# A change to a kernel

A Trainium2 kernel in raw Bass. Each change is traced through the code before it is run; then its result is given, and at the end why.

## The inputs

From the reference program:

~~~python
D_MODEL = 1024
BATCH = 1
SEQ = 512
DEPTH = 2
HEAD_DIM = 64
A_HEADS = 8
A_KV_HEADS = 2
A_GROUP = A_HEADS // A_KV_HEADS
A_WINDOW = 128
A_BLOCK = 128
A_BAND_BLOCKS = 3
B_HEADS = 8
GRID_W = 64
B_MAX_ROWS = 8
B_WIN_C = 16
B_QBLOCK_C = 16
B_KBAND_C = 32
FFN_HIDDEN = -(-8 * D_MODEL // (3 * 256)) * 256
ROPE_THETA = 10000.0
EPS = 1e-6
NEG = -1e30
A_Q_W = A_HEADS * HEAD_DIM
A_KV_W = A_KV_HEADS * HEAD_DIM
B_W = B_HEADS * HEAD_DIM
IN_WIDTHS = [A_Q_W, A_KV_W, A_KV_W, B_W, B_W, B_W, D_MODEL, D_MODEL]
IN_COLS = sum(IN_WIDTHS)
IN_SPLITS = np.cumsum(IN_WIDTHS)[:-1].tolist()
RET_HEADS = 4
RET_HEAD_DIM = 128
RET_WIDTH = RET_HEADS * RET_HEAD_DIM
RET_CHUNK = 128
ROPE_BASE = 10000.0
HGRN_HEADS = 4
HGRN_HEAD_DIM = 128
HGRN_WIDTH = HGRN_HEADS * HGRN_HEAD_DIM
HGRN_CHUNK = 32
CONV_WIDTH = 512
CONV_KERNEL = 31
N_BRANCH = 3
D_FF = 2816
FFN_CONV_KERNEL = 3
ALPHA = (2.0 * DEPTH) ** 0.25
BETA = (8.0 * DEPTH) ** -0.25
LN_EPS = 1e-5
D_IN = sum(IN_SEGMENTS)
def setup_inputs(seed=0):
    out = dict(first_inputs(seed))
    for name, value in second_inputs(seed + 1).items():
        if name != "x":
            out[name + "_2"] = value
    return out
def setup_inputs(seed=0):
    import zlib
    import numpy as np
    out = dict(_drawn_inputs(seed))
    spreads = {}
    factors = {'attn_norm_g': 2.806,
     'q_norm_a': 8.0,
     'k_norm_a': 8.0,
     'sink_a': 8.0,
     'q_norm_b': 6.513,
     'k_norm_b': 6.383,
     'conv_ln_g_2': 2.845,
     'conv_ln_b_2': 2.936}
    for name, (base, spread) in spreads.items():
        noise = np.random.default_rng([zlib.crc32(name.encode()), seed]).standard_normal(out[name].shape)
        drawn = base * np.exp(spread * noise) if base else spread * noise
        out[name] = __import__('jax').numpy.asarray(drawn.astype(out[name].dtype))
    for name, factor in factors.items():
        out[name] = (out[name] * factor).astype(out[name].dtype)
    return out
~~~

## The kernel

This version passes the check below. Parts that the changes do not touch are left out, as marked.

~~~python
import collections
import itertools
import numpy as np
import concourse.bass as bass
from concourse import mybir
P = 128
SEQ = 512
TT = SEQ // P
D = 1024
DC = D // P
DEPTH = 2
PANEL = 2048
# ... lines 13 to 16 left out
EPS2 = 1e-5
# ... lines 18 to 50 left out
    def mark(self, eng, *names):
        self.count[eng] += 1
        for name in names:
            assert name not in self.found, name
            self.found[name] = (eng, self.count[eng])
        return self.sems[eng], 1
    def after(self, *name):
        if self.known is None:
            return self.sems["pe"], 1
        eng, count = self.known[name]
        return self.sems[eng], count
# ... lines 62 to 70 left out
class Schedule:
# ... lines 72 to 97 left out
    def bias(self, l, h):
        self.loads.append(("bias", (l, h), 0, None))
# ... lines 100 to 105 left out
        for _, job in cols:
# ... lines 107 to 123 left out
        for i, (cc, job) in enumerate(cols):
# ... lines 125 to 159 left out
def schedule_one():
# ... lines 161 to 181 left out
    for l in range(DEPTH):
# ... lines 183 to 201 left out
        def head_scale(c):
# ... lines 203 to 205 left out
            elif 5 < c < 14:
                s.add("scale", l, c)
# ... lines 208 to 266 left out
        def bias_pair(g):
            for h in (2 * g, 2 * g + 1):
                s.temp("bm", 2, ("bm", l, h))
                s.add("bias", l, h)
            if g < 7:
                load_bias_pair(g + 1)
        def load_bias_pair(g):
            for h in (2 * g, 2 * g + 1):
                s.temp("bias", 2, ("bias", l, h))
                s.bias(l, h)
# ... lines 277 to 317 left out
        n = ffn_stages(s, n, l, (lambda c: rms_chunk(s, l + 1, "attn", c)) if l + 1 < DEPTH else
                       (lambda c: s.add("lead", c)), ada_panel, root=lambda: rms_root(s, l, "ffn"))
# ... lines 320 to 353 left out
def taps_beside(group, free):
    kinds = [item[0] for item in group]
    if not kinds or kinds[0] == "orec":
# ... lines 357 to 382 left out
def ffn_stages(s, n, l, column, between=lambda: None, root=None, halfway=None):
    for part, (u0, nu) in enumerate(FFN_PARTS):
        for j in range(nu // 2):
# ... lines 386 to 388 left out
            if root and u0 + j == 0:
                root()
# ... lines 391 to 396 left out
            if root:
# ... lines 398 to 426 left out
def schedule_two():
# ... lines 428 to 444 left out
    for l in range(DEPTH):
# ... lines 446 to 449 left out
        def run(item):
            kind = item[0]
            if kind in ("vt2", "rscore", "oss", "level", "cross", "cmean", "css"):
# ... lines 453 to 460 left out
            if kind in ("oss", "css"):
# ... lines 462 to 479 left out
        def finish(branch, h):
            while any(item[2:4] == (branch, h) and item[0] not in ("orec", "oend") for group in chain for item in group):
                step()
        def follow(*groups):
            if chain and chain[-1][0][0] == "orec":
                orec, oend = chain.pop()
                groups = groups[:1] + (groups[1] + (orec,), groups[2], groups[3] + (oend,)) + groups[4:]
            chain.extend(groups)
        def evacuate(job):
# ... lines 489 to 501 left out
            if t in ("rg", "gg"):
# ... lines 503 to 511 left out
                follow(*first, (item("oss"),), (item("orec"), item("oend")))
                if (b, i) == ("h", 3):
                    orec, oend = chain.pop()
                    chain.extend(((orec,), (), (oend,)))
# ... lines 516 to 525 left out
        for i, (kind, a, b) in enumerate(heads + gates + closing):
# ... lines 527 to 623 left out
    def put(self, name, shape, dtype=F32, size=4):
        words = int(np.prod(shape[1:]))
        t = self.nc.alloc_sbuf_tensor_at(f"{name}_{self.tag}", shape, dtype, offset=self.at)
        self.at += (words * size + 31) // 32 * 32
        assert self.at <= self.end, (name, self.at, self.end)
        return t
# ... lines 630 to 651 left out
class Common:
    def __init__(self, nc, tag, s, steps, keep, mem, landed):
        self.nc, self.tag, self.s, self.steps, self.keep, self.landed = nc, tag, s, steps, keep, landed
# ... lines 655 to 661 left out
    def reuse(self, eng, name):
        prev = self.s.before(name)
        if prev is not None:
            eng.wait_ge(*self.steps.after("free", prev))
    def load_panels(self, sp, weights, load_bias=None, load_cond=None, load_ada=None, load_x=None, load_masks=None):
        for kind, src, words, n in self.s.loads:
# ... lines 668 to 671 left out
            if kind == "bias":
# ... lines 673 to 733 left out
    def out_of(self, job):
        return self.bank[self.s.bank(job)]
    def slot(self, ring, name):
        return self.s.tmp[ring].slot[name]
    def root(self, act, dve, job, rs, scale, eps):
        nc, steps = self.nc, self.steps
        tile = self.rs[self.slot("rs", rs)][:]
        if act is not None:
            self.reuse(act, rs)
            act.wait_ge(*steps.after(*job))
            nc.scalar.activation(tile, self.out_of(job)[:], ACT.Sqrt, bias=self.keep.eps[eps][:, 0:1],
                                 scale=scale).then_inc(*steps.mark("act", ("root",) + rs, ("free", job)))
        if dve is not None:
            dve.wait_ge(*steps.after("root", *rs))
            nc.vector.reciprocal(tile, tile).then_inc(*steps.mark("dve", ("recip",) + rs))
        return tile
def gate_stage(k, act, l, br, c):
    s, steps = k.s, k.steps
    job, sg = ("gate", l, br, c), ("sg", l, br, c)
# ... lines 753 to 758 left out
    job, sg, ym, mt = ("yp", l, br, c), ("sg", l, br, c), ("ym", l, c), ("mt", l, br, c)
# ... lines 760 to 789 left out
    C2 = 4058.0 / 2 ** 21
    C3 = float(TWO_PI - C1 - C2)
    MAGIC = 12582912.0
    ang, n, *rs = tmp
    if dve is not None:
        if 0 in parts:
            dve.wait_ge(*known_pos)
            nc.vector.tensor_copy(n, pos_i).then_inc(*steps.mark("dve", (name, "pos")))
            dve.wait_ge(*steps.after(name, "pos"))
            nc.vector.tensor_scalar(ang, n, inv, None, ALU.mult).then_inc(*steps.mark("dve", (name, "ang")))
            dve.wait_ge(*steps.after(name, "ang"))
        for f in parts:
            turn = (0.25, 0.0)[f]
            r = rs[f % len(rs)]
            if f == 1 and len(rs) == 1:
                dve.wait_ge(*steps.after(name, 0))
            nc.vector.tensor_scalar(n, ang, 1.0 / TWO_PI, turn, ALU.mult, ALU.add).then_inc(*steps.mark("dve", (name, f, 0)))
            dve.wait_ge(*steps.after(name, f, 0))
            nc.vector.tensor_scalar(n, n, MAGIC, None, ALU.add).then_inc(*steps.mark("dve", (name, f, 1)))
            dve.wait_ge(*steps.after(name, f, 1))
            nc.vector.tensor_scalar(n, n, MAGIC, None, ALU.subtract).then_inc(*steps.mark("dve", (name, f, 2)))
            dve.wait_ge(*steps.after(name, f, 2))
            nc.vector.scalar_tensor_tensor(out=r, in0=n, scalar=-C1, in1=ang, op0=ALU.mult, op1=ALU.add)\
                .then_inc(*steps.mark("dve", (name, f, 3)))
            dve.wait_ge(*steps.after(name, f, 3))
            nc.vector.scalar_tensor_tensor(out=r, in0=n, scalar=-C2, in1=r, op0=ALU.mult, op1=ALU.add)\
                .then_inc(*steps.mark("dve", (name, f, 4)))
            dve.wait_ge(*steps.after(name, f, 4))
            nc.vector.scalar_tensor_tensor(out=r, in0=n, scalar=-C3, in1=r, op0=ALU.mult, op1=ALU.add)\
                .then_inc(*steps.mark("dve", (name, f, 5)))
            dve.wait_ge(*steps.after(name, f, 5))
            shift = np.pi / 2 if f == 0 else 0.0
            nc.vector.tensor_scalar(r, r, shift, float(np.float32(3.1415925)), ALU.add, ALU.min)\
                .then_inc(*steps.mark("dve", (name, f, 6)))
            dve.wait_ge(*steps.after(name, f, 6))
            nc.vector.tensor_scalar(r, r, -float(np.float32(3.1415925)), None, ALU.max)\
                .then_inc(*steps.mark("dve", (name, f, 7)))
    if act is not None:
        for f, dst in enumerate((cos, sin)):
            act.wait_ge(*steps.after(name, f, 7))
            nc.scalar.activation(dst, rs[f % len(rs)], ACT.Sin).then_inc(*steps.mark("act", (name, f)))
class Keep:
    def __init__(self, nc, mem):
        mem.line()
        self.X = mem.put("X", [P, DC, SEQ])
        self.ident = mem.put("ident", [P, P])
# ... lines 836 to 841 stand in the diff
    s = schedule_one()
    with ExitStack() as ctx:
        def sem(name):
            return ctx.enter_context(nc.semaphore(name + "_1"))
        sems = {e: sem(e + "_steps") for e in ("pe", "act", "dve", "pool")}
        steps = Steps(sems, known)
        landed = [sem(f"panel_landed{i}") for i in range(RAW_SLOTS)]
        const_landed, rest_landed, gain_landed = sem("const_landed"), sem("rest_landed"), sem("gain_landed")
        mask_landed, pos_landed = sem("mask_landed"), sem("pos_landed")
        x_landed = [sem(f"x_landed{i}") for i in range(X_PARTS)]
        bias_landed = [sem(f"bias_landed{i}") for i in range(2)]
        cond_landed, ada_landed = sem("cond_landed"), [sem(f"ada_landed{i}") for i in range(2)]
        mem = io["mem"]("b1")
        keep = io["keep"]
        k = Common(nc, "b1", s, steps, keep, mem, landed)
        k.bank = banks
        bd64 = mem.put("bd64", [P, P])
        rot64 = mem.put("rot64", [P, P])
        vec = mem.put("vec", [P, DEPTH, NV1])
        bada = mem.put("bada", [P, DEPTH, 48])
        mx, nm, ns, den, es, rec = (mem.put(n, [P, 2, 2]) for n in ("mx", "nm", "ns", "den", "es", "rec"))
        mem.line()
        maskA, maskB = mem.put("maskA", [P, 5 * P]), mem.put("maskB", [P, 5 * P])
        cos, sin = mem.put("cos", [P, SEQ]), mem.put("sin", [P, SEQ])
        ulow = mem.at
        k.Uhi, k.Ulo = mem.put("Uhi", [P, DC, SEQ], R32), mem.put("Ulo", [P, DC, SEQ], R32)
        area = mem.at
        QA, KD, VA = mem.put("QA", [P, 4, SEQ]), mem.put("KD", [P, 2, SEQ]), mem.put("VA", [P, TT, P])
        past_a = mem.at
        k.sg = [mem.put(f"sg{i}", [P, SEQ]) for i in range(2)]
        ym7 = mem.put("ym7", [P, SEQ])
        area_b = mem.at
        QB, KB, VB = mem.put("QB", [P, 4, SEQ]), mem.put("KB", [P, 4, SEQ]), mem.put("VB", [P, TT, 4 * P])
        sc_at = mem.at
        sc = [mem.put(f"sc{i}", [P, 384]) for i in range(6)]
        bm_at = mem.at
        bm = [mem.put(f"bm{i}", [P, 5 * P]) for i in range(2)]
        rel = [mem.put(f"rel{i}", [P, 8, 48]) for i in range(2)]
        pt = [mem.put(f"pt{i}", [P, 384]) for i in range(4)]
        qa, RX, EQ = mem.put("qa", [P, SEQ]), mem.put("RX", [P, SEQ]), mem.put("EQ", [P, SEQ])
        k.rs = [qa, mem.put("rs", [P, SEQ])]
        def shared(name, start, count):
            m = mem.again(start, start + count * SEQ * 4)
            return [m.put(f"{name}{i}", [P, SEQ]) for i in range(count)]
        upper = 4 * SEQ * 4
        qn = shared("qn", ulow + upper, 4)
# ... lines 888 to 900 left out
        after, mark, slot, reuse = steps.after, steps.mark, k.slot, k.reuse
        X = keep.X
# ... lines 903 to 912 left out
        def invert(dve, l, c):
            r = k.rs[slot("rs", ("rs", l, c))][:]
            dve.wait_ge(*after("root", l, c))
            nc.vector.reciprocal(r, r).then_inc(*mark("dve", ("recip", l, c)))
            dve.wait_ge(*after("recip", l, c))
# ... lines 918 to 921 left out
        def _(sp):
            def load_bias(l, h):
                reuse(sp, ("bias", l, h))
# ... lines 925 to 930 left out
            def load_x(i):
                cs = slice(i * DC // X_PARTS, (i + 1) * DC // X_PARTS)
                sp.dma_start(X[:, cs], d["x"][:, cs]).then_inc(x_landed[i], 16)
                if i == X_PARTS - 1:
                    for dst, src in ((keep.ones[:], d["ones"]), (keep.eps[EPS1][:], d["eps1"])):
# ... lines 936 to 994 left out
        def _(act):
            for dst, src in ((pos_i[:], d["pos1"].partition_broadcast(P)), (invt[:], d["inv64"])):
                act.dma_start(dst, src).then_inc(pos_landed, 16)
            rest = ((keep.ident[:], d["ident"]), (bd64[:], d["bd64"]), (rot64[:], d["rot64"]),
                    (bada[:], d["bada"]), (keep.eps[EPS2][:], d["eps2"]))
# ... lines 1000 to 1003 left out
            for kind, *a in s.items:
# ... lines 1005 to 1022 left out
                elif kind == "rstd":
# ... lines 1024 to 1029 left out
                    nc.scalar.activation(RX[:], k.out_of(("ss", l, w))[:], ACT.Sqrt, bias=keep.eps[EPS1][:, 0:1],
                                         scale=1.0 / D).then_inc(*mark("act", ("norm", l, w), ("free", ("ss", l, w))))
                elif kind == "h":
# ... lines 1033 to 1037 left out
                    nc.scalar.activation(k.Hhi[:, c], X[:, c], ACT.Identity,
                                         scale=vcol(l, "attn_g" if w == "attn" else "ffn_g", c))\
                        .then_inc(*mark("act", ("hi", "h", l, w, c)))
                elif kind == "evz":
# ... lines 1042 to 1056 left out
                    nc.scalar.activation(qn[slot("qn", ("qn", l, c))][:], z, ACT.Identity, scale=g)\
                        .then_inc(*mark("act", ("qn", l, c), ("free", ("z", l, c))))
                elif kind == "ss":
# ... lines 1060 to 1062 left out
                    nc.scalar.activation(rs, rs, ACT.Sqrt).then_inc(*mark("act", ("root", l, c)))
                elif kind == "soft":
# ... lines 1065 to 1072 left out
                    for j, h in enumerate(heads):
                        p = scores_of(l, h, t)
                        nc.scalar.activation(p, p, ACT.Exp, bias=nm[:, i % 2, j:j + 1],
# ... lines 1076 to 1119 left out
        def _(dve):
            for kind, *a in s.items:
# ... lines 1122 to 1181 left out
                elif kind == "scale":
# ... lines 1183 to 1189 left out
                elif kind == "rope":
# ... lines 1191 to 1207 left out
                    else:
                        for i, (g, half) in enumerate(((0, 0), (0, 1), (1, 0), (1, 1))):
                            src = slice(64 * g, 64 * g + 64)
                            names = [("qk", l, c), ("free", ("rs", l, c)), ("free", ("t2", l, c))] if i == 3 else [("kd", l, i)]
                            nc.vector.tensor_tensor(KD[64 * half:64 * half + 64, g], v[src], r[src], ALU.mult)\
# ... lines 1213 to 1219 left out
                elif kind == "bias":
# ... lines 1221 to 1224 left out
                    for i, (lo, nk, at) in enumerate(((0, 48, P), (16, 16, 0), (16, 16, 4 * P))):
                        names = [("bm", l, h), ("free", ("bias", l, h))] if i == 2 else [("bmp", l, h, i)]
# ... lines 1227 to 1289 left out
                elif kind == "ada":
# ... lines 1291 to 1296 left out
                    for j in (2 * i, 2 * i + 1):
                        w = ada[i % 2][:, j % 2]
                        nc.vector.tensor_tensor_reduce(w, w, cond[:], 1.0, bada[:, l, j:j + 1], ALU.mult, ALU.add,
                                                       keep.mod[:, l, j:j + 1]).then_inc(*mark("dve", ("mod", l, j)))
# ... lines 1301 to 1342 left out
        def _(pe):
            seen = set()
            for kind, *a in s.items:
# ... lines 1346 to 1349 left out
                elif kind == "rstd":
# ... lines 1351 to 1355 left out
                    nc.tensor.matmul(k.out_of(("ss", l, w))[:], keep.ones[:], qa[:], start=True, stop=True)\
# ... lines 1357 to 1369 left out
                elif kind == "vt":
# ... lines 1371 to 1373 left out
                    for t in range(TT):
                        mm = nc.tensor.transpose(k.out_of(("vt", l, c))[:, ktile(t)], vf[slot("vf", ("vf", l, c))][:, ktile(t)],
                                                 keep.ident[:])
                    mm.then_inc(*mark("pe", ("vt", l, c), ("free", ("vf", l, c))))
                elif kind == "score":
# ... lines 1379 to 1391 left out
                    for run in runs:
                        n = len(run) * P
                        for h in heads:
                            Q, K, c, kc = (QA, KD, h // 2, h // 4) if i < HALF else (QB, KB, (h - 8) // 2, (h - 8) // 2)
                            half = slice(64 * (h % 2), 64 * (h % 2) + 64)
                            mm = nc.tensor.matmul(k.out_of(("score", l, h, t))[:, at:at + n], Q[half, c, ktile(t)],
                                                  K[half, kc, run[0] * P:run[0] * P + n], start=True, stop=True)
# ... lines 1399 to 1401 left out
                elif kind == "tp":
                    l, i = a
                    heads, t = pair(i)
                    for h in heads:
# ... lines 1406 to 1408 left out
                        for j in range(len(token_tiles(t)[0])):
                            mm = nc.tensor.transpose(k.out_of(("tp", l, h, t))[:, ktile(j)], p[:, ktile(j)], keep.ident[:])
# ... lines 1411 to 1433 left out
def block_two(nc, io, known, banks, ctx):
# ... lines 1435 to 1441 left out
    mem, keep, d, end = io["mem"]("b2"), io["keep"], io["dram"], io["end"]
    k = Common(nc, "b2", s, steps, keep, mem, landed)
# ... lines 1444 to 1471 left out
    k.rs = [mem.put(f"rs{i}", [P, SEQ]) for i in range(2)]
# ... lines 1473 to 1498 left out
    after, mark, slot, reuse = steps.after, steps.mark, k.slot, k.reuse
    cq = vf[0]
    X, nv, act_e, ng, nt = keep.X, nc.vector, nc.scalar, nc.gpsimd, nc.tensor
# ... lines 1502 to 1504 left out
    def buf(name):
        return ring[name[0]][slot(name[0], name)][:]
# ... lines 1507 to 1509 left out
    def modcol(l, j):
        return keep.mod[:, l, j:j + 1]
# ... lines 1512 to 1517 left out
        return ap.rearrange("p (b two l) -> p b two l", two=2, l=L)
    tl_at, at = {}, 0
    for L in LEVELS[1:] + (128,):
        tl_at[L] = at
        at += SEQ // L
    def totals(l, h, L):
        return buf(("FT", l, "h", h)) if L == 1 else TL[:, tl_at[L]:tl_at[L] + SEQ // L]
    def at_col(j):
        return (0, 512, 896, 1152)[j]
    def residual(l, w, c):
        if l == 0 and w == "mix":
            nv.tensor_scalar(X[:, c], X[:, c], ALPHA, None, ALU.mult).then_inc(*mark("dve", ("scaled", l, w, c)))
        else:
            by = (l, "mix") if w == "ffn" else (l - 1, "ffn")
            nv.tensor_scalar(X[:, c], X[:, c], normed(*by, 2, c), normed(*by, 3, c), ALU.mult, ALU.add)\
                .then_inc(*mark("dve", ("scaled", l, w, c)))
    def shift_column(dve, ready, l, w, c):
        dve.wait_ge(*after(*ready))
        dve.wait_ge(*after("mh", l, w))
        names = [("free", ("mh", l, w))] if c == DC - 1 else []
        nv.scalar_tensor_tensor(out=X[:, c], in0=k.out_of(("mh", l, w))[:], scalar=-2.0 / D, in1=X[:, c],
                                op0=ALU.mult, op1=ALU.add).then_inc(*mark("dve", ("xs", l, w, c), *names))
    def sp_lead(sp, n):
        kind, src, words, panel = s.lead_loads[n]
        sp.dma_start(k.raw[panel % RAW_SLOTS][:, 0:words], d["w2"][src, :, 0:words]).then_inc(landed[panel % RAW_SLOTS], 16)
    def sp_work(sp):
        loads = [(vec[:], d["vec2"]), (invt[:], d["inv128"]), (pos_i[:], d["pos2"].partition_broadcast(P)),
                 (center[:], d["center"])]
        assert len(loads) == NCONST2
        for dst, src in loads:
            sp.dma_start(dst, src).then_inc(const_landed, 16)
        k.load_panels(sp, d["w2"])
        for c in range(DC):
            sp.wait_ge(*after("xn", DEPTH - 1, "ffn", c))
            sp.dma_start(d["out"][:, c], X[:, c]).then_inc(out_landed, 16)
        sp.wait_ge(out_landed, 16 * DC)
    def pool_work(pool):
        for kind, *a in s.items:
            if kind == "tables":
                l = a[0]
                if l > 0:
                    pool.wait_ge(*after("xc", l - 1, "mix", DC - 1))
                pool.dma_start(decay[:], d["decay"]).then_inc(table_landed, 16)
                pool.dma_start(level[:], d["level"]).then_inc(table_landed, 16)
            elif kind == "pad":
                l = a[0]
# ... lines 1564 to 1569 stand in the diff
                if c > 1:
                    pool.wait_ge(*after("sx", l, w, c - 1))
                ng.tensor_tensor(sx[:], X[:, 0] if c == 1 else sx[:], X[:, c], ALU.add)\
                    .then_inc(*mark("pool", ("sx", l, w, c)))
            elif kind == "lnsq" and 0 < a[2] < 6:
                l, w, c = a
                i = SQUARED.index(c)
                pool.wait_ge(*after("lsq", l, w, c))
                if i == 1:
                    pool.wait_ge(*after("lsq", l, w, 0))
                else:
                    pool.wait_ge(*after("qa", l, w, SQUARED[i - 1]))
                if c == 5:
                    ng.tensor_tensor(xa[:], X[:, 4], X[:, 5], ALU.add).then_inc(*mark("pool", ("xa", l, w)))
                ng.tensor_tensor(qa[:], qa[:], buf(("lsq", l, w, c)), ALU.add)\
                    .then_inc(*mark("pool", ("qa", l, w, c), ("free", ("lsq", l, w, c))))
            elif kind == "lnend":
                l, w = a
                pool.wait_ge(*after("ms", l, w))
                for c in range(1, DC - 1):
                    ng.tensor_tensor(X[:, c], X[:, c], msb[:], ALU.subtract).then_inc(*mark("pool", ("xm", l, w, c)))
            elif kind == "rrot":
                l, b, h, t = a
                q = buf(("qf", l, t, h))
                if l == 0 and h == 0 and t == "rq":
# ... lines 1595 to 1600 stand in the diff
                split_stage(k, pool, "pool", ON[:], k.Uhi[:, c], k.Ulo[:, c], None, ("y", l, c, "split"),
                            ("on", l, b, h))
            elif kind == "csum":
                l = a[0]
                name = ("sq", l, "c", "sum")
                reuse(pool, name)
                pool.wait_ge(*after("cv", l, 0, CONV_K - 1))
                pool.wait_ge(*after("cv", l, 1, CONV_K - 1))
                ng.tensor_tensor(buf(name), acc[:, 0], acc[:, 1], ALU.add).then_inc(*mark("pool", ("csum", l, 1)))
                pool.wait_ge(*after("cv", l, 2, CONV_K - 1))
                pool.wait_ge(*after("csum", l, 1))
                ng.tensor_tensor(buf(name), buf(name), acc[:, 2], ALU.add).then_inc(*mark("pool", ("csum", l, 2)))
            elif kind == "csq":
                l = a[0]
                pool.wait_ge(*after("free", ("vf", l, "gi", 2)))
                for c in (1, 2):
                    pool.wait_ge(*after("sq", l, "c", c))
                    if c == 1:
                        pool.wait_ge(*after("sq", l, "c", 0))
                    else:
                        pool.wait_ge(*after("sqsum", l, 1))
                    names = [("sqsum", l, c), ("free", ("sq", l, "c", c))]
                    ng.tensor_tensor(cq[:], buf(("sq", l, "c", 0)) if c == 1 else cq[:], buf(("sq", l, "c", c)), ALU.add)\
                        .then_inc(*mark("pool", *names, *([("free", ("sq", l, "c", 0))] if c == 1 else [])))
            elif kind == "cfin":
                l, c = a
                split_stage(k, pool, "pool", acc[:, c], k.Uhi[:, 8 + c], k.Ulo[:, 8 + c], None,
                            ("y", l, 8 + c, "split"), ("acc", l, c))
            elif kind == "evmix":
                mix_stage(k, pool, "pool", a[0], a[1], 2, a[2])
            elif kind == "evfu":
                l, part, c = a
                u = c - FFN_PARTS[part][0]
                split_stage(k, pool, "pool", buf(("fv", l, c)), k.Uhi[:, u], k.Ulo[:, u], None, ("u", l, c),
                            ("fv", l, c))
    def act_work(act, items):
        for kind, *a in items:
            if kind == "round":
                k.split_hi(act, *a)
            elif kind == "h":
                l, w, c = a
                act_e.activation(k.Hhi[:, c], X[:, c], ACT.Identity, bias=modcol(l, c), scale=modcol(l, 8 + c))\
                    .then_inc(*mark("act", ("hi", "h", l, w, c)))
            elif kind == "sines":
                act.wait_ge(const_landed, 16 * NCONST2)
                act.wait_ge(*after("lbdiff"))
                act_e.activation(lb[:, 1], lb[:, 1], ACT.Sigmoid).then_inc(*mark("act", ("lb1",)))
                act_e.activation(oml[:, 1], oml[:, 1], ACT.Sigmoid, scale=-1.0).then_inc(*mark("act", ("oml1",)))
                build_tables(nc, None, act, steps, "tab2", None, None, [t[:] for t in tab_tmp], cos[:], sin[:], None)
            elif kind == "evp":
# ... lines 1651 to 1653 left out
                if t == "ca":
                    act.wait_ge(*after("pad", l))
                    act_e.activation(Up[:, i, PAD:], z, ACT.Copy).then_inc(*mark("act", ("ca", l, i), ("free", job)))
                elif t == "gf":
                    ft, rk = ("FT", l, "h", i), ("RK", l, "h", i)
                    if l == 1 and i == 0:
                        act.wait_ge(*after("oml1"))
                    reuse(act, ft)
                    act_e.activation(buf(ft), z, ACT.Sigmoid).then_inc(*mark("act", ("f sig", l, i)))
                    reuse(act, rk)
                    act_e.activation(buf(rk), z, ACT.Sigmoid, scale=-1.0)\
                        .then_inc(*mark("act", ("k sig", l, i), ("free", job)))
                    act.wait_ge(*after("f sig", l, i))
                    act_e.activation(buf(ft), buf(ft), ACT.Identity, bias=lb[:, l, i:i + 1], scale=oml[:, l, i:i + 1])\
                        .then_inc(*mark("act", ft))
                    act.wait_ge(*after("k sig", l, i))
                    act_e.activation(buf(rk), buf(rk), ACT.Copy, scale=oml[:, l, i:i + 1]).then_inc(*mark("act", rk))
                elif t in ("rq", "rk"):
                    qf_, qr_ = ("qf", l, t, i), ("qr", l, t, i)
                    half = P // 2
                    reuse(act, qr_)
                    act_e.activation(buf(qr_)[0:half], z[half:P], ACT.Copy, scale=-1.0)\
                        .then_inc(*mark("act", ("qr low", l, t, i)))
                    act_e.activation(buf(qr_)[half:P], z[0:half], ACT.Copy).then_inc(*mark("act", qr_))
                    reuse(act, qf_)
                    act_e.activation(buf(qf_), z, ACT.Copy).then_inc(*mark("act", qf_, ("free", job)))
                elif t in ("rv", "gi"):
                    name = ("vf", l, t, i)
                    reuse(act, name)
                    act_e.activation(buf(name), z, ACT.Copy).then_inc(*mark("act", name, ("free", job)))
                else:
                    names = [("st", l, t, i)] + ([("free", job)] if t == "cb" else [])
                    reuse(act, ("st", l, t, i))
                    act_e.activation(buf(("st", l, t, i)), z, ACT.Sigmoid).then_inc(*mark("act", *names))
            elif kind == "vt2":
                l, b, h = a
                act.wait_ge(*after("vt2", l, b, h))
                reuse(act, ("VV", l, b, h))
                act_e.activation(buf(("VV", l, b, h)), k.out_of(("vt2", l, b, h))[:], ACT.Copy)\
                    .then_inc(*mark("act", ("VV", l, b, h), ("free", ("vt2", l, b, h))))
            elif kind in ("rpv", "hpv"):
                l, b, h = a
                job = (kind, l, b, h)
                reuse(act, ("on", l, b, h))
                act.wait_ge(*after(*job))
                reuse(act, ("sq", l, b, h))
                act_e.activation(buf(("sq", l, b, h)), k.out_of(job)[:], ACT.Square)\
                    .then_inc(*mark("act", ("sq", l, b, h)))
# ... lines 1702 to 1708 stand in the diff
                split_stage(k, act, "act", ON[:], k.Uhi[:, c], k.Ulo[:, c], ("on3", l, b, h),
                            ("y", l, c, "split"), None)
            elif kind == "csq":
                l = a[0]
                for c in range(4):
                    act.wait_ge(*after("cc", l, c))
                    reuse(act, ("sq", l, "c", c))
                    act_e.activation(buf(("sq", l, "c", c)), acc[:, c], ACT.Square)\
                        .then_inc(*mark("act", ("sq", l, "c", c)))
            elif kind == "css":
                l = a[0]
                k.root(act, None, ("css", l), ("rs", l), 1.0 / SEQ, EPS2)
            elif kind == "cfin":
                l, c = a
                act.wait_ge(*after("cf1", l, c))
                reuse(act, ("st", l, "cfin", c))
                act_e.activation(buf(("st", l, "cfin", c)), acc[:, c], ACT.Sigmoid, bias=vcol(l, "conv_beta", c))\
                    .then_inc(*mark("act", ("st", l, "cfin", c)))
                if c % 2 == 1:
                    for c in (c - 1, c):
                        split_stage(k, act, "act", acc[:, c], k.Uhi[:, 8 + c], k.Ulo[:, 8 + c], ("cf3", l, c),
                                    ("y", l, 8 + c, "split"), None)
            elif kind == "evgate":
                gate_stage(k, act, *a)
            elif kind == "evmix":
                if a[1:] == [2, 0]:
                    for c in (7, 11):
                        act.wait_ge(*after("y", a[0], c, "split"))
                mix_stage(k, act, "act", a[0], a[1], 2, a[2])
            elif kind == "lnsq":
                l, w, c = a
                dst = qa[:] if c == 0 else buf(("lsq", l, w, c))
                if c > 0:
                    reuse(act, ("lsq", l, w, c))
                act.wait_ge(*after("xc", l, w, c))
                act_e.activation(dst, X[:, c], ACT.Square).then_inc(*mark("act", ("lsq", l, w, c)))
                if c == 6:
                    i = 2 * l + (w == "ffn")
                    act_e.activation(idle_root[:, i:i + 1], keep.eps[EPS2][:, 0:1], ACT.Sqrt)\
                        .then_inc(*mark("act", ("root table", l, w)))
            elif kind == "lnend":
                l, w = a
                mn, rs = k.out_of(("mn", l, w))[:], ("rs", l, w)
                act.wait_ge(*after("mn", l, w))
                act_e.activation(m2[:], mn, ACT.Square, scale=1.0 / D).then_inc(*mark("act", ("m2", l, w)))
                act_e.activation(msb[:], mn, ACT.Copy, scale=1.0 / D).then_inc(*mark("act", ("ms", l, w), ("free", ("mn", l, w))))
                act.wait_ge(*after("var", l, w))
                act_e.activation(buf(rs), buf(rs), ACT.Sqrt, bias=keep.eps[EPS2][:, 0:1])\
                    .then_inc(*mark("act", ("root", l, w)))
            elif kind == "lnx":
                l, w, c, to = a
                act.wait_ge(*after("xr", l, w, c))
                if to:
                    act_e.activation(k.Hhi[:, c], X[:, c], ACT.Identity, bias=normed(l, w, 1, c),
                                     scale=normed(l, w, 0, c)).then_inc(*mark("act", ("hi", "h", *to, c)))
                    reuse(act, ("hf", *to, c))
                    act_e.activation(buf(("hf", *to, c)), X[:, c], ACT.Identity, bias=normed(l, w, 1, c),
                                     scale=normed(l, w, 0, c)).then_inc(*mark("act", ("hf", *to, c)))
                else:
                    act_e.activation(X[:, c], X[:, c], ACT.Identity, bias=vcol(l, "ln2_b", c),
                                     scale=vcol(l, "ln2_g", c)).then_inc(*mark("act", ("xn", l, w, c)))
            elif kind == "evfg" or kind == "evfu":
# ... lines 1771 to 1774 left out
                act_e.activation(buf(dst), k.out_of(job)[:], ACT.Identity, bias=vcol(l, "fconv_b", ch),
                                 scale=vcol(l, "fconv_w", 3 * ch + 2)).then_inc(*mark("act", dst))
                if kind == "evfg":
                    act.wait_ge(*after("ft", l, "fa", c, 0))
                    reuse(act, ("fs", l, c))
                    act_e.activation(buf(("fs", l, c)), buf(dst), ACT.Sigmoid).then_inc(*mark("act", ("fs", l, c)))
# ... lines 1781 to 1784 left out
    def dve_work(dve, items):
        for kind, *a in items:
            if kind == "rest":
                k.split_lo(dve, *a)
            elif kind == "setup":
# ... lines 1790 to 1797 left out
                for (l, w), (j, ln, to, m) in NORMS.items():
                    g, b = (vec[:, l, V2[ln + x]:V2[ln + x] + 8] for x in ("_g", "_b"))
                    scale, shift = keep.mod[:, to, m + 8:m + 16], keep.mod[:, to, m:m + 8]
                    nv.tensor_tensor(coef[:, j, 0], g, scale, ALU.mult).then_inc(*mark("dve", ("coef", j, 0)))
                    nv.tensor_tensor(coef[:, j, 1], b, scale, ALU.mult).then_inc(*mark("dve", ("coef", j, 1)))
# ... lines 1803 to 1854 left out
                    nv.scalar_tensor_tensor(out=acc[:, c], in0=k.out_of(("cmean", l))[:], scalar=-1.0 / SEQ,
                                            in1=acc[:, c], op0=ALU.mult, op1=ALU.add).then_inc(*mark("dve", *names))
            elif kind == "css":
                k.root(None, dve, ("css", a[0]), ("rs", a[0]), 1.0 / SEQ, EPS2)
            elif kind == "cfin":
                l, c = a
                dve.wait_ge(*after("recip", "rs", l))
                names = [("cf1", l, c)] + ([("free", ("rs", l))] if c == 3 else [])
                nv.scalar_tensor_tensor(out=acc[:, c], in0=acc[:, c], scalar=vcol(l, "conv_g", c), in1=buf(("rs", l)),
                                        op0=ALU.mult, op1=ALU.mult).then_inc(*mark("dve", *names))
                if c % 2 == 1:
                    for c in (c - 1, c):
                        dve.wait_ge(*after("st", l, "cfin", c))
                        nv.scalar_tensor_tensor(out=acc[:, c], in0=acc[:, c], scalar=vcol(l, "conv_beta", c),
                                                in1=buf(("st", l, "cfin", c)), op0=ALU.add, op1=ALU.mult)\
                            .then_inc(*mark("dve", ("cf3", l, c), ("free", ("st", l, "cfin", c))))
            elif kind == "rrot":
                l, b, h, t = a
                name = ("RQ" if t == "rq" else "RK", l, b, h)
                u, v = buf(("qf", l, t, h)), buf(("qr", l, t, h))
                if l == 0 and h == 0 and t == "rq":
                    dve.wait_ge(*after("tab2", 1))
                dve.wait_ge(*after("qr", l, t, h))
                nv.tensor_tensor(v, v, sin[:], ALU.mult).then_inc(*mark("dve", ("q sin", l, t, h)))
                dve.wait_ge(*after("q cos", l, t, h))
                dve.wait_ge(*after("q sin", l, t, h))
                reuse(dve, name)
                nv.tensor_tensor(buf(name), u, v, ALU.add)\
                    .then_inc(*mark("dve", name, ("free", ("qr", l, t, h)), ("free", ("qf", l, t, h))))
            elif kind == "rscore":
                l, b, h, j = a
                n = SEQ - j * P
                if j == 0:
                    reuse(dve, ("at", l, b, h))
                    if h == 0:
                        dve.wait_ge(table_landed, 32 * (l + 1))
                dve.wait_ge(*after("rscore", l, b, h, j))
                nv.tensor_tensor(AT[:, at_col(j):at_col(j) + n], k.out_of(("rscore", l, b, h, j))[:, 0:n],
                                 decay[:, h, 0:n], ALU.mult)\
                    .then_inc(*mark("dve", ("at", l, b, h, j), ("free", ("rscore", l, b, h, j))))
            elif kind == "oss":
                l, b, h = a
                dve.wait_ge(*after("on", l, b, h))
                dve.wait_ge(*after("GG", l, b, h))
                dve.wait_ge(*after("oss", l, b, h))
# ... lines 1900 to 1908 stand in the diff
                dve.wait_ge(*after("on2", l, b, h))
                dve.wait_ge(*after("recip", *rs))
                nv.tensor_tensor(ON[:], ON[:], buf(rs), ALU.mult)\
                    .then_inc(*mark("dve", ("on3", l, b, h), ("free", rs)))
            elif kind == "level" or kind == "cross":
                l, b, h, i = a
                job = (kind, l, b, h, i)
                q, kk = buf(("RQ", l, b, h)), buf(("RK", l, b, h))
                out = k.out_of(job)[:]
                dve.wait_ge(*after(*job))
                if kind == "level" and i == 0:
                    dve.wait_ge(*after("FT", l, b, h))
                    nv.tensor_tensor(q, q, buf(("FT", l, b, h)), ALU.mult).then_inc(*mark("dve", ("lv", l, h, 1)))
                    reuse(dve, ("at", l, b, h))
                    v = "p (t n) -> p t n"
                    nv.tensor_tensor(AT[:, 0:SEQ].rearrange(v, t=TT), out.rearrange(v, t=TT),
                                     keep.ident[:].unsqueeze(1).to_broadcast([P, TT, P]), ALU.mult)\
                        .then_inc(*mark("dve", ("al", l, h, 0), ("free", job)))
                    continue
                L = LEVELS[i - 1] if kind == "level" else (128, 256)[i]
                if L < 256:
                    tot = totals(l, h, L).rearrange("p (b two) -> p b two", two=2)
                    nb = SEQ // (2 * L)
                    q4, k4 = halves(q, L), halves(kk, L)
                    if L > 1:
                        dve.wait_ge(*after("tl", l, h, L))
                    dve.wait_ge(*after("lv", l, h, L))
                    nv.tensor_tensor(q4[:, :, 1], q4[:, :, 1], tot[:, :, 0:1].to_broadcast([P, nb, L]), ALU.mult)\
                        .then_inc(*mark("dve", ("lq", l, h, L)))
                    nv.tensor_tensor(k4[:, :, 0], k4[:, :, 0], tot[:, :, 1:2].to_broadcast([P, nb, L]), ALU.mult)\
                        .then_inc(*mark("dve", ("lv", l, h, 2 * L)))
                if kind == "level":
                    if h == 0 and i == 1:
                        dve.wait_ge(table_landed, 32 * (l + 1))
                    dve.wait_ge(*after("al", l, h, i - 1))
                    v = "p (t n) -> p t n"
                    nv.copy_predicated(AT[:, 0:SEQ].rearrange(v, t=TT),
                                       level[:, i - 1].unsqueeze(1).to_broadcast([P, TT, P]),
                                       out.rearrange(v, t=TT))\
                        .then_inc(*mark("dve", ("al", l, h, i), ("free", job)))
                else:
                    n, to = ((256, 512), (512, 768))[i]
                    names = [("ax", l, h, i), ("free", job)]
                    if i == 1:
                        names += [("free", ("FT", l, b, h))]
# ... lines 1954 to 1997 left out
            elif kind == "lnend":
# ... lines 1999 to 2008 left out
                dve.wait_ge(*after("root", l, w))
                nv.reciprocal(buf(rs), buf(rs)).then_inc(*mark("dve", ("recip", l, w)))
            elif kind == "lnx":
                l, w, c, to = a
                if c == 0:
                    dve.wait_ge(*after("recip", l, w))
# ... lines 2015 to 2018 left out
                nv.tensor_tensor(X[:, c], X[:, c], buf(("rs", l, w)), ALU.mult).then_inc(*mark("dve", *names))
# ... lines 2020 to 2045 left out
    def pe_work(pe):
        seen = set()
        for kind, *a in s.items:
# ... lines 2049 to 2051 left out
            elif kind == "vt2":
# ... lines 2053 to 2058 left out
                for t in range(TT):
                    if b == "r":
                        mm = nt.matmul(k.out_of(job)[:, tile(t)], buf(v)[:, tile(t)], center[:], start=True, stop=True)
                    else:
                        mm = nt.transpose(k.out_of(job)[:, tile(t)], buf(v)[:, tile(t)], keep.ident[:])
# ... lines 2064 to 2082 left out
            elif kind == "oss":
# ... lines 2084 to 2086 left out
                nt.matmul(k.out_of(job)[:], keep.ones[:], buf(("sq", l, b, h)), start=True, stop=True)\
# ... lines 2088 to 2125 left out
            elif kind == "cmean":
# ... lines 2127 to 2130 left out
                nt.matmul(k.out_of(job)[:], keep.ones[:], buf(sum_), start=True, stop=False)\
                    .then_inc(*mark("pe", ("free", sum_)))
                pe.wait_ge(*after("cv", l, 3, CONV_K - 1))
                nt.matmul(k.out_of(job)[:], keep.ones[:], acc[:, 3], start=False, stop=True).then_inc(*mark("pe", job))
            elif kind == "css":
# ... lines 2136 to 2139 left out
                nt.matmul(k.out_of(job)[:], keep.ones[:], cq[:], start=True, stop=False)
                pe.wait_ge(*after(*sq))
                nt.matmul(k.out_of(job)[:], keep.ones[:], buf(sq), start=False, stop=True)\
                    .then_inc(*mark("pe", job, ("free", sq)))
            elif kind == "lnhalf":
# ... lines 2145 to 2147 left out
                nt.matmul(k.out_of(("mh", l, w))[:], keep.ones[:], sx[:], start=True, stop=True)\
                    .then_inc(*mark("pe", ("mh", l, w)))
            elif kind == "lngather":
# ... lines 2151 to 2155 left out
                nt.matmul(k.out_of(mn)[:], keep.ones[:], xa[:], start=True, stop=False, skip_group_check=True)
                pe.wait_ge(*after("qa", l, w, 5))
                nt.matmul(k.out_of(ss)[:], keep.ones[:], qa[:], start=True, stop=False, skip_group_check=True)
            elif kind == "lnsix":
                l, w = a
                pe.wait_ge(*after("xc", l, w, 6))
                nt.matmul(k.out_of(("mn", l, w))[:], keep.ones[:], X[:, 6], start=False, stop=False,
                          skip_group_check=True)
                pe.wait_ge(*after("lsq", l, w, 6))
                nt.matmul(k.out_of(("ss", l, w))[:], keep.ones[:], buf(("lsq", l, w, 6)), start=False, stop=False,
                          skip_group_check=True).then_inc(*mark("pe", ("free", ("lsq", l, w, 6))))
            elif kind == "lnend":
# ... lines 2168 to 2170 left out
                nt.matmul(k.out_of(mn)[:], keep.ones[:], X[:, 7], start=False, stop=True, skip_group_check=True)\
                    .then_inc(*mark("pe", mn))
                pe.wait_ge(*after("lsq", l, w, 7))
                nt.matmul(k.out_of(ss)[:], keep.ones[:], buf(("lsq", l, w, 7)), start=False, stop=True,
# ... lines 2175 to 2194 left out
def constants():
# ... lines 2196 to 2198 left out
    def rotation(half):
        m = np.zeros((P, P), np.float32)
        for p in range(P):
            if p % (2 * half) < half:
                m[p + half, p] = -1.0
            else:
                m[p - half, p] = 1.0
        return m
    center = (np.eye(P) - 1.0 / P).astype(np.float32)
    def inv(half):
        f = np.power(np.float32(10000.0), -np.arange(half, dtype=np.float32) / np.float32(half)).astype(np.float32)
        return np.tile(f, P // half)[:, None].copy()
# ... lines 2211 to 2223 left out
    return dict(ident=ident, ones=ones, bd64=bd64, rot64=rotation(32), center=center, inv64=inv(32),
                inv128=inv(64), maskA=maskA, maskB=maskB, decay=decay.astype(np.float32),
                level=level.astype(np.int32), eps1=np.full((P, 1), EPS1, np.float32),
                eps2=np.full((P, 1), EPS2, np.float32))
# ... lines 2228 to 2258 left out
        for kind, u, v in sum(mixer_panels(), []):
# ... lines 2260 to 2294 left out
def program(nc, arrays, known):
# ... lines 2296 to 2298 left out
    low = Map(nc, "keep", start, end)
    keep = Keep(nc, low)
    io = dict(dram=d, keep=keep, end=end, mem=lambda tag: Map(nc, tag, low.at, end))
# ... lines 2302 to 2319 left out
~~~

## The check

Each version is built for the chip and then run in the instruction-level simulator with its race detector on. The run must end, and the outputs must be finite and agree with the reference within bounds. A version can fail by a data race, a semaphore race, a deadlock, NaN or inf, wrong values, a read of memory that it has not written, or a refusal by the build. The simulator fills memory that was never written with NaN and refuses most reads of bytes that still belong to an earlier tile.

## Change 1, to the kernel above

~~~diff
--- before.py
+++ after.py
@@ -836,6 +836,7 @@
         self.ones = mem.put("ones", [P, P])
         self.mod = mem.put("mod", [P, DEPTH, 48])
         self.eps = {EPS1: mem.put("eps1", [P, 1]), EPS2: mem.put("eps2", [P, 1])}
+        self.half = mem.put("half", [P, 1])
         mem.line()
 def block_one(nc, io, known, banks, two):
     from contextlib import ExitStack
@@ -1564,6 +1565,8 @@
                 if l > 0:
                     pool.wait_ge(*after("xr", l - 1, "ffn", DC - 1))
                 ng.memset(Up[:, :, 0:PAD], 0.0).then_inc(*mark("pool", ("pad", l)))
+                if l == 0:
+                    ng.memset(keep.half[:], -0.5).then_inc(*mark("pool", ("half",)))
             elif kind in ("evout", "evdown") and 1 <= a[-1] <= 3 and (kind == "evout" or a[1] == len(FFN_PARTS) - 1):
                 l, w, c = a[0], "mix" if kind == "evout" else "ffn", a[-1]
                 pool.wait_ge(*after("x", l, w, c))
@@ -1595,6 +1598,11 @@
                     pool.wait_ge(*after("tab2", 0))
                 pool.wait_ge(*after("qf", l, t, h))
                 ng.tensor_tensor(q, q, cos[:], ALU.mult).then_inc(*mark("pool", ("q cos", l, t, h)))
+            elif kind == "orec":
+                rs = ("rs", *a)
+                pool.wait_ge(*after("root", *rs))
+                pool.wait_ge(*after("half"))
+                ng.tensor_tensor(buf(rs), buf(rs), keep.half[:, 0:1].to_broadcast([P, SEQ]), ALU.pow).then_inc(*mark("pool", ("recip",) + rs))
             elif kind == "oend":
                 l, b, h = a
                 c = h + (4 if b == "h" else 0)
@@ -1702,7 +1710,11 @@
                 act_e.activation(ON[:], k.out_of(job)[:], ACT.Copy).then_inc(*mark("act", ("on", l, b, h), ("free", job)))
             elif kind == "oss":
                 l, b, h = a
-                k.root(act, None, ("oss", l, b, h), ("rs", l, b, h), 1.0 / P, EPS2)
+                job, rs = ("oss", l, b, h), ("rs", l, b, h)
+                reuse(act, rs)
+                act.wait_ge(*after(*job))
+                act_e.activation(buf(rs), k.out_of(job)[:], ACT.Identity, bias=keep.eps[EPS2][:, 0:1], scale=1.0 / P)\
+                    .then_inc(*mark("act", ("root",) + rs, ("free", job)))
             elif kind == "oend":
                 l, b, h = a
                 c = h + (4 if b == "h" else 0)
@@ -1900,9 +1912,6 @@
                 nv.scalar_tensor_tensor(out=ON[:], in0=ON[:], scalar=vcol(l, "ret_g" if b == "r" else "hgrn_g", h),
                                         in1=buf(("GG", l, b, h)), op0=ALU.mult, op1=ALU.mult)\
                     .then_inc(*mark("dve", ("on2", l, b, h), ("free", ("GG", l, b, h))))
-            elif kind == "orec":
-                l, b, h = a
-                k.root(None, dve, ("oss", l, b, h), ("rs", l, b, h), 1.0 / P, EPS2)
             elif kind == "oend":
                 l, b, h = a
                 rs = ("rs", l, b, h)
~~~

### Trace

1. The diff, hunk by hunk.
   - `Keep`: adds `self.half`, `[P, 1]` float32, 32 bytes per partition after padding, before the closing `mem.line()`.
   - Pool `pad`: for `l == 0` a second memset writes -0.5 into `keep.half` and marks `("half",)` on the pool semaphore.
   - Pool `orec`: a new branch waits on root and half, raises `buf(rs)` to the power of `keep.half` in place, and marks `("recip",) + rs`.
   - Act `oss`: `k.root(act, None, ...)` becomes an Identity with scale 1/P and bias EPS2, marking root and freeing the bank.
   - DVE `orec`: the branch that ran the reciprocal is removed.

2. Names. Take l=0, b="r", h=0. Act marks `("root",) + rs`, which is `("root", "rs", 0, "r", 0)`. Pool has `a = [0, "r", 0]`, so `rs = ("rs", *a)` is `("rs", 0, "r", 0)` and `after("root", *rs)` asks for the same key. Pool marks `("recip", "rs", 0, "r", 0)`, and DVE `oend` waits with `after("recip", *rs)`. The old DVE call marked that key; its branch is gone, so `assert name not in self.found` is met once per head. A middle head (0, "h", 1) and the last (1, "h", 3) differ only in tuple values. The keys agree.

3. The semaphore behind recip. `mark` stores the engine with the count, and `after` returns `self.sems[eng], count` from `known`. With `eng` now "pool", DVE `oend` waits on the pool semaphore without a textual change. Later counts on pool and DVE shift with the recorded pass. Each engine still increments its own semaphore by 1, so no second writer of a counter appears.

4. Does `half` have a writer before its first read? The memset is in the `pad` branch for l=0, and `orec` runs on the same queue with `pool.wait_ge(*after("half"))`. Core k of Pool writes and reads its own partitions, and the wait covers completion as well. If `pad` for layer 0 stood after the first `orec` in `s.items`, Pool would wait on itself. The lines that add `pad` are left out. The printed use, `act.wait_ge(*after("pad", l))` before the `ca` evacuation, calls for it before the convolution input. No printed line puts it after an `orec`; this stays a modest uncertainty.

5. Could `keep.half` overlap something in block one? It comes from the `low` map, and both block maps start at `low.at`, so its 32 bytes are not handed out again. The padding of `mem.line()` is not printed. The growth is at least absorbed or rounded by that line, and the total cannot be formed from what is printed.

6. Is the Pool operand legal? `ng.tensor_tensor(buf(rs), buf(rs), keep.half[:, 0:1].to_broadcast([P, SEQ]), ALU.pow)` has all operands in SBUF, as float32, starting at partition 0, with `[128, 512]` shapes. The second source has step 0 along the free dimension, as do the broadcasts in DVE's level code. No PSUM operand is involved: the Trainium skill's PSUM page says that GpSimd cannot touch PSUM, and Act has first brought the value out to `buf(rs)`. Whether `ALU.pow` is accepted for this instruction on Pool the Trainium skill does not say; it is the main build risk.

7. Values. Act now writes `ss/128 + EPS2`, as Identity is func(scale*in + bias). Here `ss` is a sum of squares, at least 0, so the base is at least about 1e-5 and positive. Its power -0.5 is the reciprocal root that Sqrt then reciprocal gave: for base 1e-5, about 316; for base 1, 1. No negative or zero base arises, so NaN and inf have no source. DVE `oend` multiplies `ON` by it as before.

8. Act hunk, waits. `Common.root` did `reuse(act, rs)`, a wait on `job`, then the activation. The new lines keep `reuse(act, rs)`, `act.wait_ge(*after(*job))`, and a mark of root plus `("free", job)`. PE's next user of the bank is still held by `("free", job)`. `buf(rs)` goes through `ring["rs"]` with the same slot as DVE `oend`'s `buf(rs)`. The EPS2 bias is the same tile that the Sqrt used.

9. Can the rs tile be overwritten early? Per head the accesses are Act write, Pool read and write, DVE read. Pool waits on root; DVE waits on recip; DVE marks `("free", rs)` on the multiply; the next Act writer does `reuse`. With two slots in `k.rs`, the third rs name waits on the first one's free. Every pair has a semaphore between its members, including the in-place Pool write against Act's write.

10. The removed DVE block took a wait on root and one reciprocal. Did something lean on that wait? DVE `oend` waits on on2 and on recip, and recip implies root because Pool waited for it. `on2` has its own wait on `on`, GG and oss. Nothing printed in DVE `oend` reads the oss bank. Its ordering is therefore retained through Pool.

11. Can Pool stall in a circle? Pool walks `s.items` and now stops at `orec` until Act's `oss` completes. That needs PE's `oss`, which needs Act's `sq`, which needs the value matmul. All those items precede `orec` in the chain: `follow` places `(item("oss"),)` in a group before `(item("orec"), item("oend"))`, and the merging code moves `orec` into a later group. A later `rrot` for another head waits on `qf` from Act, and DVE waits on Pool's `q cos`; these follow the order of the list. For a circle, Act, or an engine that it waits for, would have to do, before `oss`, work that needs a Pool item listed after `orec`. Act and DVE receive `items`, and the calls that pass it are left out; no printed line shows such an inversion. Pool `oend` for the head comes after `orec`, and its `split_stage` frees `("on", l, b, h)`.

12. For ("h", 3) the chain becomes `((orec,), (), (oend,))`, so `orec` is alone in its group, still before `oend`. Pool thus issues the last recip before it needs the last split.

13. Neighbours on Pool. The new memset follows the memset of `Up`, in other bytes. The pow reads bytes that Act wrote and bytes that Pool wrote, both waited for, and no uncovered read across cores remains.

14. Weighing. Names, waits, frees and values close. The riskiest new access is Pool's in-place pow on the rs tile, closed by `pool.wait_ge(*after("root", *rs))` on one side and DVE's `after("recip", *rs)` on the other. What remains is acceptance of pow on Pool, then the unseen placing of `pad` and order of `items`. The forecast is a pass, with refusal by the build as the leading alternative.

Verdict before the run: it passes the check (chance of passing: 73 in 100).

### Result

The version passed the check. It also gave the right result on a Trainium2 chip.

## Why change 1 passed

A near version read memory that it had not written, or went out of bounds:

~~~text
RuntimeError: Attempt to read data for sbuf tensor half_keep_55 (id: 12) accessed memory that's uninitialized
~~~

From that version to this one:

~~~diff
--- before.py
+++ after.py
@@ -1566,4 +1566,6 @@
                     pool.wait_ge(*after("xr", l - 1, "ffn", DC - 1))
                 ng.memset(Up[:, :, 0:PAD], 0.0).then_inc(*mark("pool", ("pad", l)))
+                if l == 0:
+                    ng.memset(keep.half[:], -0.5).then_inc(*mark("pool", ("half",)))
             elif kind in ("evout", "evdown") and 1 <= a[-1] <= 3 and (kind == "evout" or a[1] == len(FFN_PARTS) - 1):
                 l, w, c = a[0], "mix" if kind == "evout" else "ffn", a[-1]
@@ -1600,4 +1602,5 @@
                 rs = ("rs", *a)
                 pool.wait_ge(*after("root", *rs))
+                pool.wait_ge(*after("half"))
                 ng.tensor_tensor(buf(rs), buf(rs), keep.half[:, 0:1].to_broadcast([P, SEQ]), ALU.pow).then_inc(*mark("pool", ("recip",) + rs))
             elif kind == "oend":
~~~

The place most easily broken is the new tile `keep.half`: `self.half = mem.put("half", [P, 1])` only reserves bytes, and no DMA or other instruction printed, apart from the added memset, fills them. The first reader is Pool's `ng.tensor_tensor(buf(rs), buf(rs), keep.half[:, 0:1].to_broadcast([P, SEQ]), ALU.pow)`. What keeps it right is `ng.memset(keep.half[:], -0.5)` under `if l == 0`, marked `("half",)`, with `pool.wait_ge(*after("half"))` ahead of the pow.

The near version lacks the memset and that wait and keeps the pow. Its message names `half_keep_55` and says the read "accessed memory that's uninitialized", which is the exponent operand. The deciding rule is the check's: for an ordinary operand such as this one, memory never written is not readable. It comes from the check and the message.

The memset and the wait went in together, so the run shows the need for the write; a version with the memset but without the wait was not run. By the GPSIMD skill page, consecutive Pool instructions are no barrier between Q7 cores, though here both operands start at partition 0, so each core reads what it wrote itself.

The rest holds by names: Act marks `("root",) + rs`, Pool waits on it and marks `("recip",) + rs`, and DVE `oend` waits on that.

The trace in hindsight. The forecast was right. Step 4 decided it: it asked who writes `half` before the first read and named the memset and the wait, the very lines the near version lacks. Steps 7, 8 and 9 cover the values, the freed PSUM bank and the rs tile; the mean square plus EPS2 stays positive, so the power is finite. The result settles the doubts left open: the build accepts `ALU.pow` on Pool with a step-0 operand (step 6), the added tile fits (step 5), and `pad` for layer 0 and the order of `items` cause no stall (steps 4 and 11). Those last points rested on left-out lines; the chip run was right too.

To carry over. When a change replaces an immediate or an engine's function with a constant held in a new on-chip tile, find the instruction that writes that tile and the wait that puts it before the first read; reserving the tile writes nothing.
